# A change to a kernel

A Trainium2 kernel in Tile. Each change is traced through the code before it is run; then its result is given, and at the end why.

## The reference

~~~python
import numpy as np
def setup_inputs():
    return {
        "x": np.random.randn(8192, 8192).astype(np.float32),
        "k": 1,
    }
def reference(x: np.ndarray, k: int) -> np.ndarray:
    return np.rot90(x, k)
import numpy as _np_drawn
_drawn = setup_inputs
def setup_inputs():
    _np_drawn.random.seed(146725708)
    return _drawn()
~~~

## The kernel

This version passes the check below.

~~~python
import copy
import concourse.bass as bass
import concourse.tile as tile
from concourse import mybir
P = 128
R = 1024
T = R // P
W = 4096
G = 4
J = W // (G * P)
CH = G * P
F = G * R
SLOTS = T * J - 1
END = T // 2
H = 2
LAND = 2
OUTS = 3
FEW = 16
LEFT = 4
LINE = 1024
HEAD = 224
def whole_reads(nc):
    for fn in nc.m.functions:
        for block in fn.blocks:
            for n, ins in enumerate(block.instructions):
                if not isinstance(ins, mybir.InstDMACopy):
                    continue
                src = ins.ins[0]
                ap = [list(d) for d in src.ap]
                if len(ap) == 3 and ap[2][0] == 1 and ap[1][0] == ap[2][1]:
                    ap = [ap[0], [1, 1], [1, ap[1][1] * ap[2][1]]]
                    block.instructions[n] = copy.replace(
                        ins,
                        ins=[copy.replace(src, ap=ap)],
                        ant_dge_precooked=False,
                    )
def slot(kk, t, j):
    at = t * J + j if kk % 2 == 0 else J + t + j * T
    return (at + kk // 2 * (J + 1)) % SLOTS
def kernel_body(tc: tile.TileContext, x: bass.AP, k: bass.AP, out: bass.AP):
    nc = tc.nc
    assert k == 1, f"only k=1 supported, got {k}"
    nc.at_finalize(whole_reads)
    N, M = x.shape
    dt = x.dtype
    macros = [(r0, c0) for r0 in range(0, N, R) for c0 in range(0, M, W)]
    KK = len(macros)
    n_out = KK * J
    n_load = KK * T
    assert T == J
    outs = [(kk, range(T), [j]) for kk in range(KK - 1) for j in range(J)]
    wide = T // END
    for t in range(0, T, END):
        for j in range(0, J, wide):
            outs.append((KK - 1, range(t, t + END), range(j, j + wide)))
    assert len(outs) == n_out
    n_few = n_out - J + 2
    kk, ts, js = outs[n_few]
    assert len(js) == 2 and END * P * H * G == F
    blocks = [(j, g * P, P) for j in reversed(js) for g in range(G)]
    few = [[(js[-1], g * P // 2 + h * FEW, P // 2) for g in range(G)] for h in range(H)]
    outs[n_few] = (kk, ts, js, few)
    outs.insert(n_few + 1, (kk, ts, js, [blocks[2 : 2 + G], blocks[2 + G :]]))
    n_out += 1
    def halves(n):
        if len(outs[n]) == 4:
            return outs[n][3]
        blocks = [(j, g * P, P) for j in reversed(outs[n][2]) for g in range(G)]
        return [blocks[: len(blocks) // H], blocks[len(blocks) // H :]]
    order = [(kk, a, b) for kk in range(KK) for a in range(T) for b in range(J)]
    for i, (kk, t, j) in enumerate(order):
        if i >= SLOTS:
            pk, pj, pt = order[i - SLOTS]
            assert slot(kk, t, j) == slot(pk, pt, pj)
    with tc.tile_critical():
        head = nc.alloc_sbuf_tensor("head", [P, HEAD], dt)
        ident, scratch = head[:, :P], head[:, P : P + 1]
        bufs = [nc.alloc_sbuf_tensor(f"buf{i}", [P, F], dt) for i in range(LAND + OUTS)]
        ring = nc.alloc_sbuf_tensor("ring", [P, SLOTS * CH], dt)
        for b in bufs:
            assert nc.lookup_mloc(b).addr % LINE == 0
        ps = [
            nc.alloc_psum_tensor(f"ps{h}", [P, F // H], mybir.dt.float32)
            for h in range(H)
        ]
        s_id = nc.alloc_semaphore("s_id")
        s_land = [nc.alloc_semaphore(f"s_land{i}") for i in range(LAND + OUTS)]
        s_store = [nc.alloc_semaphore(f"s_store{i}") for i in range(LAND + OUTS)]
        s_rev = nc.alloc_semaphore("s_rev")
        s_first = nc.alloc_semaphore("s_first")
        s_half = nc.alloc_semaphore("s_half")
        s_ev = [nc.alloc_semaphore(f"s_ev{h}") for h in range(H)]
        s_few = nc.alloc_semaphore("s_few")
        def load_buf(m):
            if m < T:
                return m % (LAND + OUTS)
            return LAND + 2 if m == T else (m - T - 1) % LAND
        def out_buf(n):
            e = n - (KK * J - J)
            if e < 0:
                return LAND + (n + 1) % OUTS
            ends = [load_buf(n_load - 2)]
            ends += [LAND + (KK * J - J + i + 1) % OUTS for i in range(OUTS)]
            ends += [load_buf(n_load - 1)]
            few = n_few - (KK * J - J)
            if e != few:
                ends.pop(few)
                e -= e > few
            return ends[e % len(ends)]
        def room_for(e, n):
            b = out_buf(n)
            stores = [i for i in range(n) if out_buf(i) == b]
            loads = [i for i in range(n_load) if load_buf(i) == b]
            assert n_few not in stores
            if stores:
                e.wait_ge(s_store[b], 16 * len(stores))
            elif loads:
                e.wait_ge(s_rev, rev[loads[-1], J - 1])
        def evict(n, h):
            parts = halves(n)
            width = parts[h][0][2]
            f = len(parts[h]) * len(outs[n][1]) * P
            return (
                bufs[out_buf(n)][:width, h * F // H : h * F // H + f],
                ps[h][:width, :f],
            )
        pieces, rev = {}, {}
        done = 0
        for m in range(n_load):
            kk, t = divmod(m, T)
            got = []
            if m >= T:
                full = (s_half, H * (m - T + 1))
                first = (s_first, m - T + 2)
            else:
                full = None
                first = (s_first, 1) if t == T - 1 else None
            begin = wide if kk == KK - 1 else 1
            cuts = [0, begin, J - 1, J] if t == T - 1 else [0, J - 1, J]
            if m < T - 1:
                cuts = [0, J]
            for lo, hi in zip(cuts[:-1], cuts[1:]):
                got.append((lo, hi, first if hi == J else full if lo == 0 else None))
                done += 1
                for j in range(lo, hi):
                    rev[m, j] = done
            pieces[m] = got
        def runs(kk, t, lo, hi):
            at = [slot(kk, t, j) for j in range(lo, hi)]
            i = 0
            while i < len(at):
                n = 1
                step = at[i + 1] - at[i] if i + 1 < len(at) else 1
                if step > 0:
                    while i + n < len(at) and at[i + n] - at[i + n - 1] == step:
                        n += 1
                else:
                    step = 1
                yield lo + i, n, at[i], step
                i += n
        def load(e, m):
            r0, c0 = macros[m // T]
            b = load_buf(m)
            e.dma_start(
                out=bufs[b][:], in_=x[r0 + m % T * P : r0 + (m % T + 1) * P, c0 : c0 + W]
            ).then_inc(s_land[b], 16)
        def uses_before(n_or_m, buf):
            return sum(buf(i) == buf(n_or_m) for i in range(n_or_m))
        for m in range(LAND + OUTS):
            load(nc.sync, m)
        with nc.Block() as block:
            @block.gpsimd
            def _(e):
                e.memset(ident, 0.0).then_inc(s_id, 1)
                e.wait_ge(s_id, 1)
                e.affine_select(
                    out=ident,
                    in_=ident,
                    compare_op=mybir.AluOpType.not_equal,
                    fill=1.0,
                    base=0,
                    pattern=[[-1, P]],
                    channel_multiplier=1,
                ).then_inc(s_id, 1)
            @block.sync
            def _(e):
                for m in range(LAND + OUTS, n_load):
                    last = [i for i in range(m) if load_buf(i) == load_buf(m)]
                    e.wait_ge(s_rev, rev[last[-1], J - 1])
                    load(e, m)
                kk, ts, js, _ = outs[n_few]
                b = out_buf(n_few)
                top = M - macros[kk][1] - (js[-1] + 1) * CH
                left = macros[kk][0] + ts[0] * P
                rows = len(ts) * P
                for h in range(H):
                    e.wait_ge(s_ev[h], n_few + 1)
                    for at in (0, 2 * FEW):
                        for d in range(LEFT):
                            first = top + h * FEW + at + d
                            e.dma_start(
                                out=bass.AP(
                                    tensor=out.tensor,
                                    offset=out[first : first + 1, left : left + 1].offset,
                                    ap=[[LEFT * M, FEW // LEFT], [4 * FEW * M, G], [1, rows]],
                                ),
                                in_=bufs[b][
                                    at + d : at + FEW : LEFT, h * F // H : (h + 1) * F // H
                                ].rearrange("m (g f) -> m g f", f=rows),
                            ).then_inc(s_few, 16)
                e.wait_ge(s_few, 16 * 2 * H * LEFT)
                for b in range(LAND + OUTS):
                    n = sum(out_buf(i) == b and i != n_few for i in range(n_out))
                    if n:
                        e.wait_ge(s_store[b], 16 * n)
            @block.vector
            def _(e):
                for m in range(n_load):
                    kk, t = divmod(m, T)
                    b = load_buf(m)
                    a = bufs[b][:].rearrange("p (j c) -> p j c", c=CH)
                    e.wait_ge(s_land[b], 16 * (uses_before(m, load_buf) + 1))
                    for lo, hi, wait in pieces[m]:
                        if wait:
                            e.wait_ge(*wait)
                        for j, n, at, step in runs(kk, t, lo, hi):
                            v = ring[:, at * CH : (at + (n - 1) * step + 1) * CH]
                            i = e.tensor_copy(
                                out=bass.AP(
                                    tensor=v.tensor,
                                    offset=v.offset,
                                    ap=[v.ap[0], [step * CH, n], [1, CH]],
                                ),
                                in_=a[:, j : j + n, ::-1],
                            )
                        i.then_inc(s_rev, 1)
                for n in range(KK * J - J, n_out):
                    room_for(e, n)
                    e.wait_ge(s_half, H * (n + 1))
                    out_v, in_v = evict(n, H - 1)
                    e.tensor_copy(out=out_v, in_=in_v).then_inc(s_ev[H - 1], 1)
            @block.tensor
            def _(e):
                seen = {}
                def wait(sem, n):
                    if seen.get(sem, 0) < n:
                        seen[sem] = n
                        e.wait_ge(sem, n)
                e.wait_ge(s_id, 2)
                for n, (kk, ts, js, *_) in enumerate(outs):
                    parts = halves(n)
                    rows = len(ts) * P
                    def transpose(t, h, b):
                        j, off, width = parts[h][b]
                        if n:
                            wait(s_ev[h], n)
                        wait(s_rev, rev[kk * T + t, j])
                        at = slot(kk, t, j) * CH + off
                        f = b * rows + (t - ts[0]) * P
                        i = e.transpose(
                            ps[h][:width, f : f + P], ring[:, at : at + width], ident
                        )
                        if t == ts[-1] and b == len(parts[h]) - 1:
                            i.then_inc(s_half, 1)
                        elif t == ts[0] and h == H - 1 and b == len(parts[h]) - 1:
                            i.then_inc(s_first, 1)
                    order = [
                        (t, h, b) for h in range(H) for b in range(len(parts[h])) for t in ts
                    ]
                    if js[0] == 0 and kk < KK - 1:
                        order.sort()
                    for t, h, b in order:
                        transpose(t, h, b)
            @block.scalar
            def _(e):
                e.wait_ge(s_id, 2)
                e.copy(scratch, ident[:, :1])
                for n, (kk, ts, js, *_) in enumerate(outs):
                    r0, c0 = macros[kk]
                    parts = halves(n)
                    rows = len(ts) * P
                    b = out_buf(n)
                    room_for(e, n)
                    for h in range(H if kk < KK - 1 else H - 1):
                        e.wait_ge(s_half, H * n + h + 1)
                        out_v, in_v = evict(n, h)
                        e.copy(out_v, in_v).then_inc(s_ev[h], 1)
                    if n == n_few:
                        continue
                    groups = sum(len(part) for part in parts)
                    top = M - c0 - js[0] * CH - groups * P
                    left = r0 + ts[0] * P
                    for h in range(H):
                        e.wait_ge(s_ev[h], n + 1)
                    e.dma_start(
                        out=out[top : top + groups * P, left : left + rows].rearrange(
                            "(g m) f -> m g f", m=P
                        ),
                        in_=bufs[b][:, : groups * rows].rearrange("m (g f) -> m g f", f=rows),
                    ).then_inc(s_store[b], 16)
_INS = ['x', 'k']
_OUTS = [((8192, 8192), 'float32')]
_NUMBERS = {'k': 1}
def kernel(**inputs):
    import numpy as _np
    import concourse.bacc as _bacc
    import concourse.tile as _tile
    from concourse import mybir as _mybir
    from concourse.bass_utils import run_bass_kernel_spmd as _run
    nc = _bacc.Bacc("TRN2", target_bir_lowering=False, num_devices=1)
    arrays, args = {}, []
    for name in _INS:
        if name in _NUMBERS:
            args.append(_NUMBERS[name])
            continue
        a = _np.ascontiguousarray(inputs[name])
        if a.dtype.kind in "iu":
            a = a.astype(_np.int64)
        arrays[f"in_{name}_dram"] = a
        args.append(nc.dram_tensor(f"in_{name}_dram", a.shape, _mybir.dt.from_np(a.dtype), kind="ExternalInput").ap())
    for i, (shape, dtype) in enumerate(_OUTS):
        dt = _mybir.dt.from_np(_np.dtype(dtype))
        args.append(nc.dram_tensor(f"out_{i}_dram", shape, dt, kind="ExternalOutput").ap())
    with _tile.TileContext(nc) as tc:
        kernel_body(tc, *args)
    r = _run(nc, [arrays], core_ids=[0])
    got = tuple(r.results[0][f"out_{i}_dram"] for i in range(len(_OUTS)))
    return got[0]
~~~

## The check

Each version is built for the chip and then run in the instruction-level simulator with its race detector on. The run must end, and the outputs must be finite and agree with the reference within bounds. A version can fail by a data race, a semaphore race, a deadlock, NaN or inf, wrong values, a read of memory that it has not written, or a refusal by the build. The simulator fills memory that was never written with NaN and refuses most reads of bytes that still belong to an earlier tile. Tile gives a tile its slot at its first write; tiles of one tag take their slots in the order in which the code first writes them, while other ready work may be reordered; a deadlock over slots is found when the kernel is built. The race detector takes semaphore waits and drains, with what follows from them, as order. Queue order serves between TensorE's matmuls and transposes, except in the row-tile case below; on another engine it does not order a compute instruction's write after an earlier compute instruction's read, whatever the distance. It also counts as data races, when nothing orders them, two engines on one PSUM bank and 32-partition quadrant, reads included; two matmuls from different row tiles of one tiling mode into one bank and quadrant; and two Pool instructions in which different Q7 cores both read or both write the same 16 partitions, the cores being counted from each operand's start partition. A wait on an engine's compute instruction covers its earlier compute instructions. Most reads of SBUF or PSUM bytes last written under another tensor's name are refused, padding included.

## Change 1, to the kernel above

~~~diff
--- before.py
+++ after.py
@@ -11,12 +11,16 @@
 CH = G * P
 F = G * R
 SLOTS = T * J - 1
+Q = 32
+BY_DVE = 8
+BY_PE = [0, 4]
 END = T // 2
 H = 2
 LAND = 2
 OUTS = 3
 FEW = 16
 LEFT = 4
+FEW_AT = 3
 LINE = 1024
 HEAD = 224
 def whole_reads(nc):
@@ -35,8 +39,7 @@
                         ant_dge_precooked=False,
                     )
 def slot(kk, t, j):
-    at = t * J + j if kk % 2 == 0 else J + t + j * T
-    return (at + kk // 2 * (J + 1)) % SLOTS
+    return t * J + j if kk % 2 == 0 else j * J + t
 def kernel_body(tc: tile.TileContext, x: bass.AP, k: bass.AP, out: bass.AP):
     nc = tc.nc
     assert k == 1, f"only k=1 supported, got {k}"
@@ -54,24 +57,31 @@
         for j in range(0, J, wide):
             outs.append((KK - 1, range(t, t + END), range(j, j + wide)))
     assert len(outs) == n_out
-    n_few = n_out - J + 2
-    kk, ts, js = outs[n_few]
+    outs = [(*o, [(j, g * P, P) for j in reversed(o[2]) for g in range(G)]) for o in outs]
+    n_few = n_out - FEW_AT
+    kk, ts, js, blocks = outs[n_few]
     assert len(js) == 2 and END * P * H * G == F
-    blocks = [(j, g * P, P) for j in reversed(js) for g in range(G)]
-    few = [[(js[-1], g * P // 2 + h * FEW, P // 2) for g in range(G)] for h in range(H)]
+    few = [(js[-1], g * P // 2 + h * FEW, P // 2) for h in range(H) for g in range(G)]
     outs[n_few] = (kk, ts, js, few)
-    outs.insert(n_few + 1, (kk, ts, js, [blocks[2 : 2 + G], blocks[2 + G :]]))
+    outs.insert(n_few + 1, (kk, ts, js, blocks[2:]))
     n_out += 1
-    def halves(n):
-        if len(outs[n]) == 4:
-            return outs[n][3]
-        blocks = [(j, g * P, P) for j in reversed(outs[n][2]) for g in range(G)]
-        return [blocks[: len(blocks) // H], blocks[len(blocks) // H :]]
-    order = [(kk, a, b) for kk in range(KK) for a in range(T) for b in range(J)]
-    for i, (kk, t, j) in enumerate(order):
-        if i >= SLOTS:
-            pk, pj, pt = order[i - SLOTS]
-            assert slot(kk, t, j) == slot(pk, pt, pj)
+    def in_quadrants(kk, j):
+        return kk < KK - 1 and j not in BY_PE
+    moved = [in_quadrants(kk, js[0]) for kk, _, js, _ in outs]
+    parts, seen = {}, 0
+    for n, (kk, ts, js, blocks) in enumerate(outs):
+        if moved[n]:
+            continue
+        end = len(blocks) * len(ts) * P
+        ends = [F // H, F - CH, F] if kk < KK - 1 else [F // H, end]
+        parts[n] = []
+        for i, (lo, hi) in enumerate(zip([0, *ends], ends)):
+            parts[n].append((seen, i % H, lo, hi))
+            seen += 1
+    def moved_until(n):
+        return sum(moved[: n + 1])
+    def turned_until(n):
+        return sum(len(parts[i]) for i in range(n + 1) if i in parts)
     with tc.tile_critical():
         head = nc.alloc_sbuf_tensor("head", [P, HEAD], dt)
         ident, scratch = head[:, :P], head[:, P : P + 1]
@@ -83,13 +93,15 @@
             nc.alloc_psum_tensor(f"ps{h}", [P, F // H], mybir.dt.float32)
             for h in range(H)
         ]
+        corner = ps[1][:, F // H - CH :]
         s_id = nc.alloc_semaphore("s_id")
         s_land = [nc.alloc_semaphore(f"s_land{i}") for i in range(LAND + OUTS)]
         s_store = [nc.alloc_semaphore(f"s_store{i}") for i in range(LAND + OUTS)]
         s_rev = nc.alloc_semaphore("s_rev")
-        s_first = nc.alloc_semaphore("s_first")
         s_half = nc.alloc_semaphore("s_half")
-        s_ev = [nc.alloc_semaphore(f"s_ev{h}") for h in range(H)]
+        s_ev = nc.alloc_semaphore("s_ev")
+        s_dve = nc.alloc_semaphore("s_dve")
+        s_act = nc.alloc_semaphore("s_act")
         s_few = nc.alloc_semaphore("s_few")
         def load_buf(m):
             if m < T:
@@ -102,10 +114,6 @@
             ends = [load_buf(n_load - 2)]
             ends += [LAND + (KK * J - J + i + 1) % OUTS for i in range(OUTS)]
             ends += [load_buf(n_load - 1)]
-            few = n_few - (KK * J - J)
-            if e != few:
-                ends.pop(few)
-                e -= e > few
             return ends[e % len(ends)]
         def room_for(e, n):
             b = out_buf(n)
@@ -116,48 +124,75 @@
                 e.wait_ge(s_store[b], 16 * len(stores))
             elif loads:
                 e.wait_ge(s_rev, rev[loads[-1], J - 1])
-        def evict(n, h):
-            parts = halves(n)
-            width = parts[h][0][2]
-            f = len(parts[h]) * len(outs[n][1]) * P
-            return (
-                bufs[out_buf(n)][:width, h * F // H : h * F // H + f],
-                ps[h][:width, :f],
-            )
+        def neighbours(js):
+            cuts = [i for i in range(1, len(js)) if js[i] != js[i - 1] + 1]
+            return [js[lo:hi] for lo, hi in zip([0, *cuts], [*cuts, len(js)])]
         pieces, rev = {}, {}
         done = 0
         for m in range(n_load):
             kk, t = divmod(m, T)
-            got = []
-            if m >= T:
-                full = (s_half, H * (m - T + 1))
-                first = (s_first, m - T + 2)
+            by_pe = list(range(J)) if kk == KK - 1 else BY_PE
+            rest = [j for j in range(J) if j not in by_pe]
+            if t < T - 1:
+                got = [js for js in (by_pe, rest) if js]
             else:
-                full = None
-                first = (s_first, 1) if t == T - 1 else None
-            begin = wide if kk == KK - 1 else 1
-            cuts = [0, begin, J - 1, J] if t == T - 1 else [0, J - 1, J]
-            if m < T - 1:
-                cuts = [0, J]
-            for lo, hi in zip(cuts[:-1], cuts[1:]):
-                got.append((lo, hi, first if hi == J else full if lo == 0 else None))
+                if kk == KK - 1:
+                    got = [by_pe[:wide], by_pe[wide:-1], by_pe[-1:]]
+                else:
+                    got = [by_pe[:1], *neighbours(rest[:-1]), by_pe[1:], rest[-1:]]
+            assert sorted(j for js in got for j in js) == list(range(J))
+            pieces[m] = got
+            for js in got:
                 done += 1
-                for j in range(lo, hi):
+                for j in js:
                     rev[m, j] = done
-            pieces[m] = got
-        def runs(kk, t, lo, hi):
-            at = [slot(kk, t, j) for j in range(lo, hi)]
-            i = 0
-            while i < len(at):
-                n = 1
-                step = at[i + 1] - at[i] if i + 1 < len(at) else 1
-                if step > 0:
-                    while i + n < len(at) and at[i + n] - at[i + n - 1] == step:
-                        n += 1
-                else:
-                    step = 1
-                yield lo + i, n, at[i], step
-                i += n
+        def spaced(js):
+            step = js[1] - js[0] if len(js) > 1 else 1
+            n = 1
+            while n < len(js) and js[n] - js[n - 1] == step:
+                n += 1
+            if n == len(js):
+                return js[0], [[step, n]]
+            far = js[n] - js[0]
+            assert js == [js[0] + i * far + s * step for i in range(len(js) // n) for s in range(n)]
+            return js[0], [[far, len(js) // n], [step, n]]
+        def at(v, first, dims):
+            return bass.AP(
+                tensor=v.tensor, offset=v[:, first : first + 1].offset, ap=[v.ap[0], *dims]
+            )
+        def landed(b, js):
+            j, dims = spaced(js)
+            return at(
+                bufs[b][:], (j + 1) * CH - 1, [*([s * CH, n] for s, n in dims), [-1, CH]]
+            )
+        def chunk(kk, t, js):
+            if (t, js[0]) == (T - 1, J - 1):
+                if kk < KK - 1:
+                    return at(corner, 0, [[CH, 1], [1, CH]])
+                return at(ring[:], 0, [[CH, 1], [1, CH]])
+            s, dims = spaced([slot(kk, t, j) for j in js])
+            assert max(slot(kk, t, j) for j in js) < SLOTS
+            return at(ring[:], s * CH, [*([d * CH, n] for d, n in dims), [1, CH]])
+        def moves(n, share):
+            kk, ts, (j,), _ = outs[n]
+            rows = len(ts) * P
+            cut = T - 1 if j == J - 1 else T
+            s, ((step, _),) = spaced([slot(kk, t, j) for t in ts[:cut]])
+            for lo, hi, v, first in ((0, cut, ring[:], s * CH), (cut, T, corner, 0)):
+                for a, q in share if lo < hi else []:
+                    yield (
+                        at(
+                            bufs[out_buf(n)][q * Q : q * Q + Q, :],
+                            lo * P + a * Q,
+                            [[P, hi - lo], [rows, G], [1, Q]],
+                        ),
+                        at(
+                            v[a * Q : a * Q + Q, :],
+                            first + q * Q,
+                            [[step * CH, hi - lo], [P, G], [1, Q]],
+                        ),
+                    )
+        pairs = [(a, q) for q in range(P // Q) for a in range(P // Q)]
         def load(e, m):
             r0, c0 = macros[m // T]
             b = load_buf(m)
@@ -194,7 +229,7 @@
                 left = macros[kk][0] + ts[0] * P
                 rows = len(ts) * P
                 for h in range(H):
-                    e.wait_ge(s_ev[h], n_few + 1)
+                    e.wait_ge(s_ev, parts[n_few][h][0] + 1)
                     for at in (0, 2 * FEW):
                         for d in range(LEFT):
                             first = top + h * FEW + at + d
@@ -218,27 +253,23 @@
                 for m in range(n_load):
                     kk, t = divmod(m, T)
                     b = load_buf(m)
-                    a = bufs[b][:].rearrange("p (j c) -> p j c", c=CH)
+                    n = m - T
+                    if n >= 0 and moved[n]:
+                        room_for(e, n)
+                        for to, of in moves(n, pairs[:BY_DVE]):
+                            i = e.tensor_copy(out=to, in_=of)
+                        i.then_inc(s_dve, 1)
                     e.wait_ge(s_land[b], 16 * (uses_before(m, load_buf) + 1))
-                    for lo, hi, wait in pieces[m]:
-                        if wait:
-                            e.wait_ge(*wait)
-                        for j, n, at, step in runs(kk, t, lo, hi):
-                            v = ring[:, at * CH : (at + (n - 1) * step + 1) * CH]
-                            i = e.tensor_copy(
-                                out=bass.AP(
-                                    tensor=v.tensor,
-                                    offset=v.offset,
-                                    ap=[v.ap[0], [step * CH, n], [1, CH]],
-                                ),
-                                in_=a[:, j : j + n, ::-1],
-                            )
-                        i.then_inc(s_rev, 1)
-                for n in range(KK * J - J, n_out):
-                    room_for(e, n)
-                    e.wait_ge(s_half, H * (n + 1))
-                    out_v, in_v = evict(n, H - 1)
-                    e.tensor_copy(out=out_v, in_=in_v).then_inc(s_ev[H - 1], 1)
+                    if n >= 0:
+                        if moved[n]:
+                            e.wait_ge(s_act, moved_until(n))
+                        else:
+                            e.wait_ge(s_half, turned_until(n))
+                    for js in pieces[m]:
+                        if (m, js[0]) == (n_load - 1, J - 1):
+                            e.wait_ge(s_half, turned_until(KK * J - J))
+                        turn = e.transpose if in_quadrants(kk, js[0]) else e.tensor_copy
+                        turn(out=chunk(kk, t, js), in_=landed(b, js)).then_inc(s_rev, 1)
             @block.tensor
             def _(e):
                 seen = {}
@@ -247,51 +278,65 @@
                         seen[sem] = n
                         e.wait_ge(sem, n)
                 e.wait_ge(s_id, 2)
-                for n, (kk, ts, js, *_) in enumerate(outs):
-                    parts = halves(n)
+                used = {}
+                for n, (kk, ts, js, blocks) in enumerate(outs):
+                    if moved[n]:
+                        continue
                     rows = len(ts) * P
-                    def transpose(t, h, b):
-                        j, off, width = parts[h][b]
-                        if n:
-                            wait(s_ev[h], n)
-                        wait(s_rev, rev[kk * T + t, j])
-                        at = slot(kk, t, j) * CH + off
-                        f = b * rows + (t - ts[0]) * P
-                        i = e.transpose(
-                            ps[h][:width, f : f + P], ring[:, at : at + width], ident
-                        )
-                        if t == ts[-1] and b == len(parts[h]) - 1:
-                            i.then_inc(s_half, 1)
-                        elif t == ts[0] and h == H - 1 and b == len(parts[h]) - 1:
-                            i.then_inc(s_first, 1)
+                    if n == KK * J - J:
+                        wait(s_act, moved_until(n))
+                        wait(s_dve, moved_until(n))
                     order = [
-                        (t, h, b) for h in range(H) for b in range(len(parts[h])) for t in ts
+                        (part, f) for part in parts[n] for f in range(part[2], part[3], P)
                     ]
                     if js[0] == 0 and kk < KK - 1:
-                        order.sort()
-                    for t, h, b in order:
-                        transpose(t, h, b)
+                        late = parts[n][-1]
+                        order.sort(key=lambda o: (o[0] == late, o[1] % rows, o[1]))
+                    last = dict(order)
+                    for part, f in order:
+                        _, h, lo, _ = part
+                        j, off, width = blocks[f // rows]
+                        t = ts[f % rows // P]
+                        if used.get(h, part) != part:
+                            wait(s_ev, used[h][0] + 1)
+                        wait(s_rev, rev[kk * T + t, j])
+                        i = e.transpose(
+                            ps[h][:width, f - lo : f - lo + P],
+                            chunk(kk, t, [j])[:, 0, off : off + width],
+                            ident,
+                        )
+                        if f == last[part]:
+                            i.then_inc(s_half, 1)
+                            used[h] = part
             @block.scalar
             def _(e):
                 e.wait_ge(s_id, 2)
                 e.copy(scratch, ident[:, :1])
-                for n, (kk, ts, js, *_) in enumerate(outs):
+                for n, (kk, ts, js, blocks) in enumerate(outs):
                     r0, c0 = macros[kk]
-                    parts = halves(n)
                     rows = len(ts) * P
                     b = out_buf(n)
                     room_for(e, n)
-                    for h in range(H if kk < KK - 1 else H - 1):
-                        e.wait_ge(s_half, H * n + h + 1)
-                        out_v, in_v = evict(n, h)
-                        e.copy(out_v, in_v).then_inc(s_ev[h], 1)
-                    if n == n_few:
-                        continue
-                    groups = sum(len(part) for part in parts)
+                    if moved[n]:
+                        e.wait_ge(s_rev, rev[kk * T + T - 1, js[0]])
+                        for to, of in moves(n, pairs[BY_DVE:]):
+                            i = e.copy(to, of)
+                        i.then_inc(s_act, 1)
+                        e.wait_ge(s_act, moved_until(n))
+                        e.wait_ge(s_dve, moved_until(n))
+                    else:
+                        for k, h, lo, hi in parts[n]:
+                            width = blocks[0][2]
+                            e.wait_ge(s_half, k + 1)
+                            e.copy(
+                                bufs[b][:width, lo:hi], ps[h][:width, : hi - lo]
+                            ).then_inc(s_ev, 1)
+                        if n == n_few:
+                            continue
+                        e.wait_ge(s_ev, turned_until(n))
+                    groups = len(blocks)
                     top = M - c0 - js[0] * CH - groups * P
                     left = r0 + ts[0] * P
-                    for h in range(H):
-                        e.wait_ge(s_ev[h], n + 1)
                     e.dma_start(
                         out=out[top : top + groups * P, left : left + rows].rearrange(
                             "(g m) f -> m g f", m=P
~~~

### Trace

1. The diff, hunk by hunk.
- Constants: Q=32, BY_DVE=8, BY_PE=[0,4], FEW_AT=3.
- `slot` loses the modulo: t*8+j for even kk, j*8+t for odd kk.
- `outs` entries gain `blocks`; new `moved`, `parts`, `moved_until`, `turned_until`.
- `corner = ps[1][:, 1536:]`; `s_first` goes; `s_ev` becomes one semaphore; `s_dve`, `s_act` are new.
- `out_buf` loses the `pop`; `evict` and `runs` go; new `neighbours`, `spaced`, `at`, `landed`, `chunk`, `moves`, `pairs`.
- Sync: the wait before the few-stores.
- Vector: quadrant moves, `e.transpose` or `tensor_copy` into ring or corner; the final evictions go.
- Tensor: only unmoved outputs. Scalar: moves and all evictions.

2. Constants. T=8, J=8, CH=512, F=4096, SLOTS=63, END=4, wide=2, KK=16, n_load=128. n_few=128-3=125; formerly 128-8+2=122. outs[125] = (15, t 4..7, js 2..3), so `len(js) == 2` holds. After the insert n_out=129. Entry 126 has 6 blocks: end=3072, parts (0,2048),(2048,3072). No allocation grows.

3. Slots. Loads of macro kk, row t, write slots t*8+j (even kk). Output (kk,j) reads slots t*8+j for all t. Load (kk+1, t'=j) writes j'*8+t', the same set. So load m reuses the slots read by output n=m-8. Slot 63 (t=7, j=7) is redirected by `chunk` to `corner` for kk<15 and to ring slot 0 for kk=15, so `max(slot) < SLOTS` holds. For t<7, rest=[1,2,3,5,6,7]: `spaced` gives step 1, n=3, far=4, and its assertion holds. For t=7 the pieces are [0],[1,2,3],[5,6],[4],[7].

4. PSUM layout. ps[1] has 2048 fp32 columns, four banks; `corner` is columns 1536..2047, its fourth bank. For kk<15 the parts are (0,2048) in ps[0], (2048,3584) in ps[1][:, :1536], (3584,4096) in ps[0]; TensorE leaves the corner bank alone. For kk=15, part (2048,4096) fills all of ps[1], corner included. The guard is `wait(s_act, moved_until(n))` and `wait(s_dve, moved_until(n))` at n=120, which covers the moves of output 119, the last readers of the corner.

5. Ring reuse on VectorE. For moved n, the ScalarE reads are covered by `e.wait_ge(s_act, moved_until(n))`. For unmoved n, `s_half >= turned_until(n)` covers TensorE's reads. VectorE's own reads remain. At m=9, n=1 is moved: VectorE runs eight `tensor_copy(out=to, in_=of)` reading ring slots 1, 9, ..., 57, then `i.then_inc(s_dve, 1)`. It then waits on `s_land` and `s_act >= 1`, and `turn(out=chunk(1, 1, [0,4]))` writes slots 1 and 33. Is that write ordered after VectorE's own reads of slots 1 and 33? The vector block has no wait on `s_dve`. On ScalarE `i.then_inc(s_act, 1)` is attached to its last copy, before `e.wait_ge(s_dve, ...)`, so s_act=1 carries nothing of s_dve=1. ScalarE's copies follow `s_rev >= rev[7,1]`, an increment earlier than VectorE's moves. `s_land` for m=9: load_buf(9)=0, whose load waited on `rev[0,7]`... more exactly on the last earlier load of buffer 0, m=0, far earlier than the moves.

6. Do the bytes overlap? pairs = [(a,q)] with q outer; pairs[:8] is q in {0,1}, a in 0..3. VectorE reads partitions a*32..a*32+31, so all 128, columns q*32 + g*128 + 0..31 in each slot. The write covers all 512 columns of slots 1 and 33 on all partitions. They overlap. The check states that queue order on an engine other than TensorE does not order a compute instruction's write after an earlier compute instruction's read, whatever the distance. The passing code had no VectorE read of `ring`, so this pair is new. It is an unordered write after read, present on every schedule, at m=9.

7. What comes before m=9? Operand legality first, since a refusal comes at build.
- Moves: input starts at partition a*32, output at q*32, 32 partitions each, one input. The Trainium skill's page "VectorE: DVE Perf Modes" lists the start-partition comparison for instructions with several SBUF inputs; these copies have one. Access patterns have three free dims.
- `e.transpose` on VectorE: the same page says it transposes 32×32 blocks, and lists SBUF as its destination. Here the input has step -1 and up to three free dims ([2048,2],[512,3],[-1,512]), and at (t,j)=(7,7) the output is fp32 PSUM. VectorE may write 4-byte elements to PSUM; whether the builder accepts this transpose form, the Trainium skill does not say. This stays an open risk, not a finding.
- In the sync block `for at in (0, 2 * FEW)` binds a local name of that function only; `for k, h, lo, hi` is likewise local. Neither disturbs the outer names.

8. The corner with two readers. For j=7, n=7, cut=7, and both shares read `corner`. VectorE's share spans a=0..3, ScalarE's share (q=2,3) also a=0..3: same bank, same quadrants. VectorE's corner reads happen at m=15 before the wait on `s_act`; ScalarE's follow `s_rev >= rev[7,7]` and its own earlier waits on s_dve for output 6 only. Nothing orders the two sets of reads. The Trainium skill's page "PSUM — Partial Sum Buffer" counts read against read by two engines on one bank and quadrant as a collision, and the check counts it as a data race. This falls at n=7, later than step 6.

9. Unwritten reads. Loads 0..7 fill slots 0..62 and the corner. VectorE's moves at m=9 read slots its own transposes wrote; `room_for(e, 1)` finds out_buf(1)=4, no store, loads [4], and waits `rev[4,7]`, which covers rows t≤4 only. Rows 5..7 rest on queue order for read after write, a further possible race, earlier in the same trip. The bytes are written under the name `ring` beforehand, so the class would again be a race.

10. Progress to m=9. Output 0 is unmoved: TensorE waits `rev[t,0]`; the late part waits `s_ev >= 1`; ScalarE gives it after `s_half >= 1`. With the sort by (late, t, f), part 0 ends at f=1920 (t=7, block 1) before part 1 ends at f=2944 (t=7, block 2), so s_half counts 1, 2, 3 in part order. Part 1 also holds f up to 3456 (block 3, t=3), which sorts earlier; `last = dict(order)` is taken after the sort and picks 2944. VectorE at m=8 waits `s_half >= 3`, which is reachable. ScalarE's `room_for(0)`: buffer 3, wait `rev[3,7]`, met. No cycle stands before m=9.

11. End outputs. out_buf for e=0..8 is ends[e%5]; n_few (e=5) shares ends[0] with e=0, and the next use would be e=10, which does not exist, so `n_few not in stores` holds. blocks[2:] with top = M-c0-2*512-768 continues below the 256 rows of the few-stores.

12. Weighing. The certain fault is the write to ring slots 1 and 33 at m=9 after VectorE's own reads with no wait on `s_dve`. The unordered double read of the corner bank at n=7 follows and is of the same class. A refusal of the VectorE transpose would come first but is not shown by any printed line. The forecast is a data race.

Verdict before the run: it fails with a data race (chance of passing: 6 in 100).

### Result

The version failed with a data race.

~~~text
RaceCondition: Single-core race (core 0)
WRITE(ring) without proper synchronization with prior op READ(ring) which is DVE instruction #22, but this WRITE is only synchronized with DVE instructions through #21.
Prior Instruction I-376 : DVE TensorCopy wait:S[s_rev]>=21 out=[dt.float32@buf4_set:[[4096, 32], [128, 8], [1024, 4], [1, 32]]] in=[dt.float32@ring_set+512:[[32256, 32], [4096, 8], [128, 4], [1, 32]]] 
Current Instruction I-386 : DVE TensorCopy wait:S[s_act]>=1 out=[dt.float32@ring_set+512:[[32256, 128], [16384, 2], [1, 512]]] in=[dt.float32@buf0_set+511:[[4096, 128], [2048, 2], [-1, 512]]]  update:S[s_rev]++1
~~~

## Trying a fix

Steps 5 and 6 found this fault: DVE instruction #22, I-376, reads `ring+512`, and I-386, writing slots 1 and 33, waits only for `s_act`>=1. A `s_dve` wait is missing. Step 8's corner overlap and moves lacking their own `s_rev` wait are mended too.

~~~diff
--- before.py
+++ after.py
@@ -257,4 +257,5 @@
                     if n >= 0 and moved[n]:
                         room_for(e, n)
+                        e.wait_ge(s_rev, rev[kk * T - 1, t])
                         for to, of in moves(n, pairs[:BY_DVE]):
                             i = e.tensor_copy(out=to, in_=of)
@@ -264,4 +265,5 @@
                         if moved[n]:
                             e.wait_ge(s_act, moved_until(n))
+                            e.wait_ge(s_dve, moved_until(n))
                         else:
                             e.wait_ge(s_half, turned_until(n))
@@ -320,4 +322,6 @@
                     if moved[n]:
                         e.wait_ge(s_rev, rev[kk * T + T - 1, js[0]])
+                        if js[0] == J - 1:
+                            e.wait_ge(s_dve, moved_until(n))
                         for to, of in moves(n, pairs[BY_DVE:]):
                             i = e.copy(to, of)
~~~

The `s_dve` wait puts every ring and corner rewrite after VectorE's own reads. For j=7 ScalarE now starts after VectorE's corner reads. VectorE's moves need only earlier stores and its own earlier `s_rev` increments, so no cycle closes, and no memory is added. The remaining risk lies in later outputs that the first run never reached, chiefly the 32×32 block transposes' values and the last macro's buffers. Chance of passing: 85 in 100.

The patched version passed the check.

The run confirms that the patched waits leave no race and give right values in the simulator; the version was not run on a chip. The patch cures the reported fault with real order. For j=7 the `s_dve` wait stands before all of ScalarE's moves, so its ring reads too lose their overlap with VectorE's share, though only the corner reads need it. No run tested that wait or the `s_rev` wait alone.

## Why change 1 failed

The rule that decides is the check's: outside TensorE, queue order does not order a compute instruction's write after an earlier compute instruction's read. In the original kernel VectorE never read `ring`; TensorE did, and VectorE's rewrites waited on `s_half` and `s_first`.

Harm on a chip is unsettled: neither the failing nor the patched version was run on one.

The trace in hindsight. The forecast of a data race was right, by the right cause.

Step 5, "the last earlier load of buffer 0, m=0", is false: `load_buf(5)` is 0, so the wait is `rev[5,7]`=12, still before the moves.

Step 9, "loads [4], and waits `rev[4,7]`, which covers rows t≤4 only", is false: `load_buf(8)` is 4, so loads are [4,8] and the wait is `rev[8,7]`=21. It covers all eight rows, so no read-after-write race exists in that trip.

Step 7's doubt is settled for the build and the simulator: the VectorE transpose was accepted, and the patched version's values agree. Step 8's corner conflict at n=7 was never reached by the failing run, and the patched version orders those reads, so no run showed it.

To carry over. When a change makes an engine other than TensorE read a buffer that it later overwrites itself, check that a drain, or a wait that covers its own last read, stands before the write. The increment waited for may sit on that read or on a later compute instruction of the same engine; a wait on another engine's semaphore helps only if that increment follows a wait that covers those reads.
